# A change to a kernel

A Trainium2 kernel in raw Bass. Each change is traced through the code before it is run; then its result is given, and at the end why.

## The inputs

From the reference program:

~~~python
D_MODEL = 1024
BATCH = 1
SEQ = 512
DEPTH = 2
N_MIXERS = 2
PLE_DIM = 256
ATT_HEADS = 16
ATT_HEAD_DIM = 64
ATT_WIDTH = ATT_HEADS * ATT_HEAD_DIM
QUERY_BLOCK = 128
REC_HEADS = 8
REC_KEY_DIM = 128
REC_VAL_DIM = 128
REC_WIDTH = REC_HEADS * REC_KEY_DIM
REC_VWIDTH = REC_HEADS * REC_VAL_DIM
CHUNK = 64
N_ATT_LAYERS = (DEPTH + 1) // 2
N_REC_LAYERS = DEPTH // 2
EPS = 1e-6
DEPTH_2 = 1
HEAD_DIM = 64
N_HEADS_A = 8
N_HEADS_B = 8
WIDTH_A = N_HEADS_A * HEAD_DIM
WIDTH_B = N_HEADS_B * HEAD_DIM
ROPE_DIM = HEAD_DIM // 4
ROPE_THETA = 500000.0
IDX_HEADS = 8
IDX_DIM = 64
TOPK_MAX = 256
BLOCK_Q = 128
D_FF = 4 * D_MODEL
IN_SPLITS = (WIDTH_A, WIDTH_A, WIDTH_A,
             WIDTH_B, WIDTH_B, WIDTH_B,
             IDX_HEADS * IDX_DIM, IDX_DIM,
             IDX_HEADS,
             D_MODEL, D_MODEL)
IN_COLS = sum(IN_SPLITS)
_drawn_inputs = setup_inputs
def setup_inputs(seed=0):
    out = dict(first_inputs(seed))
    for name, value in second_inputs(seed + 1).items():
        if name != "x":
            out[name + "_2"] = value
    return out
def setup_inputs(seed=0):
    import zlib
    import numpy as np
    out = dict(_drawn_inputs(seed))
    spreads = {}
    factors = {'b_ada_2': 4.807, 'g_post_mix_2': 3.677, 'g_pre_ffn_2': 3.712, 'g_post_ffn_2': 3.82}
    for name, (base, spread) in spreads.items():
        noise = np.random.default_rng([zlib.crc32(name.encode()), seed]).standard_normal(out[name].shape)
        drawn = base * np.exp(spread * noise) if base else spread * noise
        out[name] = __import__('jax').numpy.asarray(drawn.astype(out[name].dtype))
    for name, factor in factors.items():
        out[name] = (out[name] * factor).astype(out[name].dtype)
    return out
~~~

## The kernel

This version passes the check below. Parts that the changes do not touch are left out, as marked.

~~~python
from contextlib import ExitStack
import numpy as np
import concourse.bass as bass
from concourse import mybir
P = 128
T = 512
TT = T // P
D = 1024
KT = D // P
G = 512
HD = 64
NEG = -3.0e38
# ... lines 13 to 15 left out
STK_STEPS = 12
# ... lines 17 to 37 left out
TV = "DDDDAADDADDAA"
# ... lines 39 to 44 left out
STAGES = [
    ("tv0", "AAAA", 2, 0, 0), ("v0", "AAAA", 2, 0, 0), ("fl0", "A", 0, 0, 0), ("q0", "A" * 8, 4, 0, 0), ("ka0", "AAAA", 2, 0, 0),
    ("kb0", "AAAAA", 2, 0, 0), ("ada_c", "A", 0, 0, 0), ("g0", "", 4, 0, 0),
# ... lines 48 to 54 stand in the diff
]
OUT2 = (0, 1, 2, 5)
BASE, WHO, _at = {}, "", [0, 0, 0, 0]
for _name, _who, *_use in STAGES:
    BASE[_name] = tuple(_at)
# ... lines 60 to 68 left out
PRODUCTS = [("B11", "A11", 1), ("T1", "S1", 5), ("B22", "S4", 3), ("T3", "S3", 7), ("B21", "A12", 2), ("T2", "S2", 6), ("T4", "A22", 4)]
LAST_OF_K0, LAST_OF_K1 = 2 * 3 + 1, 2 * 4 + 1
def tiles_done(step):
# ... lines 72 to 77 stand in the diff
    return sum(dense[:t + 2]) // KT
class Chain:
    def __init__(self, eng, sem):
        self.eng, self.sem, self.n = eng, sem, 0
    def mark(self, ins):
        self.n += 1
        ins.then_inc(self.sem, 1)
    def wait(self):
        self.eng.wait_ge(self.sem, self.n)
    def after(self, ins):
        self.mark(ins)
        self.wait()
def build(nc, a):
    ctx = ExitStack()
    with ctx:
# ... lines 93 to 100 left out
        slot = {x: slots[:, 4096 * j:4096 * j + 4096] for j, x in enumerate("ABCD")}
        feat = {x: slot[x][:, :].rearrange("p (k t) -> p k t", k=KT) for x in "ABCD"}
        tok = {x: slot[x][:, :].rearrange("p (t d) -> p t d", t=TT) for x in "ABCD"}
        xh, xl = sb("xh", [P, KT, T], F32R), sb("xl", [P, KT, T], F32R)
        y_at = nc.sbuf_base
        yh = sb("yh", [P, KT, T], F32R)
        yl_at = nc.sbuf_base
        yl = sb("yl", [P, KT, T], F32R)
# ... lines 109 to 121 left out
        ev = sb("ev", [P, 4, T])
        grow_at = nc.sbuf_base
        grow = sb("gain_row", [P, D])
        mask_at = nc.sbuf_base
        mask = sb("causal_mask", [P, T])
        ident = sb("ident", [P, P])
        small = sb("small_columns", [P, P + KT])
        gain0 = small[:, P:P + KT]
        modc, c_col = small[:, 0:48], small[:, 48:56]
        g_mix, g_post_mix, g_ffn, g_post_ffn = (small[:, 56 + 8 * j:64 + 8 * j] for j in range(4))
# ... lines 132 to 138 stand in the diff
        stat = sb("stat", [P, 64])
        stat2 = sb("stat2", [P, 32])
        sel_neg = sb("head_select_neg", [P, 16], F32R)
        m8 = sb("max8", [P, 8])
# ... lines 143 to 149 stand in the diff
        wki_l = nc.alloc_sbuf_tensor_at("w_ki_lo", [P, KT, P], F32R, offset=at["B"] + 8192)
        ki_raw = feat["A"][:, 7, :]
        idx_r = [feat["B"][:, j, :] for j in range(4)]
        x_cols = feat["D"]
        ada_w = [wk[:, 0:4, :], wk[:, 4:8, :], wl[:, 0:4, :]]
        ada_acc = [wl[:, j, :] for j in range(4, 8)] + [ev[:, j, :] for j in range(4)] + [wl[:, j, :] for j in range(4, 8)]
        ada_rows = ada_acc[0]
        msum = stat2[:, 0:32]
        p_cols = slot["C"][:, 0:1024].rearrange("p (k t) -> p k t", k=2)
        junk = [slot["C"][:, 2048 + D * j:3072 + D * j] for j in range(2)]
        mod_rows = slot["C"][0:48, 1024:1152]
        p_h = nc.alloc_sbuf_tensor_at("p_hi", [P, 2, T], F32R, offset=at["D"])
        p_l = nc.alloc_sbuf_tensor_at("p_lo", [P, 2, T], F32R, offset=at["D"] + 4096)
        g_row, s_row = slot["B"][:, 0:D], slot["B"][:, D:2 * D]
        g_row3, s_row3 = slot["A"][:, 0:D], slot["A"][:, D:2 * D]
        wfl = slot["B"][:, 3 * D:4 * D].rearrange("p (k n) -> p k n", k=KT)
# ... lines 166 to 199 left out
            return wk[:, 6 + tile, :] if tile < 2 else feat["A"][:, tile - 2, :]
# ... lines 201 to 212 left out
        ps = ctx.enter_context(nc.psum_tensor("banks", [P, 8, 512], F32))
        w_landed = [sem(f"w_landed{s}") for s in range(SLOTS)]
        w_split, w_ready, w_free = sem("w_split"), sem("w_ready"), sem("w_free")
        bank_full, free = sem("bank_full"), {"A": sem("free_act"), "D": sem("free_dve")}
        ev_free, hi_done = sem("ev_free"), sem("hi_done")
# ... lines 218 to 221 left out
        def sg(name):
            if name not in S:
                S[name] = sem(name)
            return S[name]
        def emptied(n):
            return free[WHO[n]], WHO[:n + 1].count(WHO[n])
        def cols(w, c0, n=G, k0=0, kn=4):
# ... lines 229 to 240 left out
        def by_bank(c, n):
            released[c] = (bank_full, n + 1)
# ... lines 243 to 251 left out
        def by_out_and_ple(l):
# ... lines 253 to 258 left out
            by_bank(BASE[f"pg{l}"][1] + 3, gate_bank(l, 7))
        def by_values(name):
            by_count(BASE[name][1])
            by_bank(BASE[name][1] + 1, BASE[name][0] + TV_V[3])
# ... lines 263 to 266 left out
        by_bank(BASE["kb0"][1] + 1, BASE["kb0"][0] + 4)
# ... lines 268 to 271 left out
        by_groups("fq1", 4)
        by_tiles("g1")
        by_out_and_ple(1)
# ... lines 275 to 281 stand in the diff
        by_tiles("gb2")
        for g in range(4):
            by_bank(BASE["merge2"][1] + g, BASE["merge2"][0] + 4 * g + 3)
        by_groups("outa2", 1)
        by_count(BASE["outb2"][1])
        by_bank(BASE["outb2"][1] + 1, out_bank(2, 3))
        by_count(BASE["norm3"][1])
        by_bank(BASE["norm3"][1] + 1, BASE["norm3"][0] + 9)
        n, c = BASE["ffn"][0], BASE["ffn"][1]
        for i in range(1, 9):
            if i < 8:
                by_group(c, n)
                by_bank(c + 2, n + 4 + LAST_OF_K0)
                by_bank(c + 3, n + 4 + LAST_OF_K1)
                n, c = n + 18, c + 4
            else:
                for g in range(2):
                    by_bank(c + g, n + 4 * g + 3)
# ... lines 300 to 303 left out
        def _(sp):
# ... lines 305 to 318 left out
            def load_beside(w, c0):
                for t in range(4):
                    s = slot_of()
                    sp.dma_start(beside_r[s], cols(w, c0 + t * 256, 256, kn=KT)).then_inc(w_landed[s], 16)
# ... lines 323 to 354 left out
            sp.wait_ge(bank_full, BASE["outb0"][0] + 4)
# ... lines 356 to 397 left out
        def _(pool):
            for c in range(BASE["ffn"][1]):
# ... lines 400 to 405 left out
                if c == BASE["norm3"][1] + 1:
                    for k in range(4):
                        pool.wait_ge(sg("n3_hi"), k + 1)
                        ins = pool.tensor_tensor(wlo[s][:, k, :], raw[s][:, k, :], wh[s][:, k, :].bitcast(F32), ALU.subtract)
# ... lines 410 to 414 left out
                for k in range(kn):
                    ins = pool.tensor_tensor(wlo[s][:, k, :], raw[s][:, k, :], wh[s][:, k, :].bitcast(F32), ALU.subtract)
                ins.then_inc(w_ready, 1)
            rounded, c = [BASE["ffn"][1] - 2], BASE["ffn"][1]
            def whole_chunk(c):
# ... lines 420 to 422 left out
                for k in range(4):
                    ins = pool.tensor_tensor(wlo[s][:, k, :], raw[s][:, k, :], wh[s][:, k, :].bitcast(F32), ALU.subtract)
                ins.then_inc(w_ready, 1)
            def low_of_b(s, n, rounds, made):
                pool.wait_ge(w_split, rounded[0] + rounds)
                pool.wait_ge(sg("t_made"), made)
                for k in range(2):
                    ins = pool.tensor_tensor(by_k_l[s][:, k, n, :], by_k_r[s][:, k, n, :], by_k_h[s][:, k, n, :].bitcast(F32), ALU.subtract)
                ins.then_inc(w_ready, 1)
            def low_of_t(j, rounds, dst, made):
                pool.wait_ge(w_split, rounded[0] + rounds)
                pool.wait_ge(sg("t_made"), made)
                for k in range(2):
                    ins = pool.tensor_tensor(dst[:, k, :], t_raw[j][:, k, :], t_high[j][:, k, :].bitcast(F32), ALU.subtract)
# ... lines 437 to 454 left out
        def _(pe):
            def wait_bank(n):
                if n >= 8:
                    pe.wait_ge(*emptied(n - 8))
            def bank(n):
                return ps[:, n % 8, :]
# ... lines 461 to 471 left out
            def group(n, c, feature_major, act_h=xh, act_l=xl, a0=0, chunks=2, kn=4, ready=None, tile_ready=None, between=None, lows_done=None, skipped=0, gap=0):
                for ch in range(chunks):
                    pe.wait_ge(w_ready, (c - 2 if lows_done is None else lows_done) + ch + 1)
                    for m in range(4):
                        at_bank = n + m + (gap if m else 0)
                        if ch == 0:
                            wait_bank(at_bank)
                            if tile_ready:
                                pe.wait_ge(*tile_ready(m))
                        for k in range(kn):
                            if ready and m == 0:
                                pe.wait_ge(ready[0], ready[1] + 4 * ch + k + 1)
                            mm = three(bank(at_bank), (c + ch) % SLOTS, k, act_h, act_l, a0 + 4 * ch + k, m,
                                       feature_major, ch == 0 and k == 0, ch == chunks - 1 and k == kn - 1)
                        if ch == chunks - 1:
                            mm.then_inc(bank_full, 1 if m else 1 + skipped)
                        elif m == 3:
                            mm.then_inc(w_free, 1)
                        if between:
                            between(ch, m)
# ... lines 492 to 511 left out
            def groups(name, count, kinds, skip=0, **kw):
                n0, c0 = BASE[name][0] + 4 * skip, BASE[name][1] + 2 * skip
# ... lines 514 to 526 left out
            def norm_and_values(name, ready):
                n0, c, _, _ = BASE[name]
# ... lines 529 to 572 left out
            def attention(x, pairs, bias, side, dense, probs, turned, q_of, k_of, v_of, ahead=None):
# ... lines 574 to 576 left out
                def scores(t):
# ... lines 578 to 580 left out
                    for q, c in ATT_ROWS[r]:
                        kw = (q + 1) * P
                        for e, out in enumerate(score_banks(t, c, kw)):
                            hs = slice(HD * e, HD * e + HD)
# ... lines 585 to 589 left out
                def biases(t, q, c):
                    i, r = divmod(t, 3)
                    kw = (q + 1) * P
                    for e, out in enumerate(score_banks(t, c, kw)):
                        hs = slice(HD * e, HD * e + HD)
# ... lines 595 to 674 left out
            def modulation_rows(ch, m):
                n = BASE["ada_r"][0]
                if ch == 1 and m == 0:
# ... lines 678 to 683 left out
                    mm.then_inc(bank_full, 1)
            groups("kb0", 1, True, between=modulation_rows, gap=1)
            n = BASE["ada_c"][0]
            pe.wait_ge(*emptied(BASE["ada_r"][0]))
# ... lines 688 to 691 left out
            mm.then_inc(bank_full, 1)
# ... lines 693 to 696 left out
            def out_and_ple(l):
                groups(f"outa{l}", 1, False, act_h=yh, act_l=yl, ready=(sg("rec_split" if l else "fox_split"), 0),
                       tile_ready=None if l else lambda m: (sg("fox_out"), 8 if m == 3 else 7),
# ... lines 700 to 702 left out
                if l == 1:
# ... lines 704 to 706 left out
                    pe.transpose(bank(n)[:, 0:P], small[:, 0:P], ident[:, :]).then_inc(bank_full, 3)
                groups(f"outb{l}", 1, False, act_h=yh, act_l=yl, skipped=0 if l else 2)
                n0, c0, _, _ = BASE[f"mid{l}"]
                pe.wait_ge(*emptied(BASE[f"pt{l}"][0] + 1))
# ... lines 711 to 744 left out
            pe.drain().then_inc(bank_full, 1)
            n = BASE["outa1"][0]
            pe.wait_ge(*emptied(n - 5))
            pe.sem_inc(sg("rec_full"), 2)
            for i in range(4):
# ... lines 750 to 752 left out
                for s in range(8):
                    if (i, s) == (0, 1):
                        pe.wait_ge(*emptied(n - 2))
                        pe.wait_ge(*emptied(n - 1))
# ... lines 757 to 806 left out
            norm_and_values("tv2", sg("tv2_xn"))
            def permuted(n, m, matrix, src):
                pe.wait_ge(*emptied(m))
                wait_bank(n)
                pe.matmul(bank(n), matrix, src, start=True, stop=True).then_inc(bank_full, 1)
            n, c, _, _ = BASE["qi2"]
            group(n, c, True)
            wait_bank(n + 4)
            pe.wait_ge(sg("ki_split"), 1)
            for k in range(KT):
                pe.matmul(bank(n + 4), wki_h[:, k, :], xh[:, k, :], start=k == 0, stop=False)
                pe.matmul(bank(n + 4), wki_h[:, k, :], xl[:, k, :], start=False, stop=False)
# ... lines 819 to 836 stand in the diff
                        pe.wait_ge(w_ready, c + (ch - 1))
                    for k in range(4):
                        mm = three(bank(n), (c + ch) % SLOTS, k, xh, xl, 4 * ch + k, m, False, ch == 0 and k == 0, ch == 1 and k == 3)
# ... lines 840 to 860 stand in the diff
                    pe.wait_ge(sg("stk_sigmoids"), 2 * (t - 1))
                for q, c in STK_ROWS[r]:
                    for e in range(2):
                        hs = slice(HD * e, HD * e + HD)
                        mm = pe.matmul(ps[:, 2 * (t % 2) + e, c:c + (q + 1) * P], feat["D"][hs, i, q * P:q * P + P],
                                       feat["D"][hs, 4 + i, 0:(q + 1) * P], start=True, stop=True)
                        if (q, c) == STK_ROWS[r][-1]:
                            mm.then_inc(sg("stk_z"), 1)
            def stick_turns(t):
                pe.wait_ge(sg("stk_att"), t + 1)
                for e in range(2):
                    for c in range(0, STK_COLS[t % 3], P):
                        tr = pe.transpose(ps[:, 4 + e, c:c + P], stk_att[t % 3][:, e, c:c + P], ident[:, :])
                tr.then_inc(sg("stk_turned"), 1)
            def stick_output(t):
                i, r = divmod(t, 3)
                if r == 0:
                    pe.wait_ge(*((sg("top_out"), 4) if i == 0 else (sg("stk_out"), i)))
                pe.wait_ge(sg("stk_moved"), t + 1)
# ... lines 880 to 888 left out
            def stick_beside(units):
                for _ in range(units):
# ... lines 891 to 895 left out
            attention("top", 4, False, "ga2", TOP_DENSE, top_s, top_p, lambda i: feat["B"][:, i, :], lambda i: feat["B"][:, 4 + i, :],
                      lambda j, hd: tok["C"][:, j, HD * hd:HD * hd + HD], ahead=first_scores)
            stick_beside(STK_AHEAD)
            for t in range(STK_STEPS):
                if t > 0:
                    stick_output(t - 1)
                if t + 2 < STK_STEPS:
                    stick_scores(t + 2)
                stick_beside(STK_DENSE[t][0])
                stick_turns(t)
# ... lines 906 to 916 stand in the diff
            group_by_halves(BASE["outb2"][0], BASE["outb2"][1], xh, xl, last=out_bank(2, 3), ahead_of_last=lambda: turn_rows(0))
            n0, c, _, _ = BASE["norm3"]
            turn_rows(1)
            def half_of(half, m, ch):
                cut, s, w = slice(2 * half * P, 2 * half * P + 2 * P), (c + ch) % SLOTS, slice(m * P, m * P + P)
                out = bank(n0 + 6 + m)[:, cut]
# ... lines 923 to 927 left out
            pe.wait_ge(*emptied(turned_rows(1) + 1))
# ... lines 929 to 934 left out
            pe.wait_ge(*emptied(turned_rows(3) + 1))
            for ch in range(2):
                for m in range(4):
                    mm = half_of(1, m, ch)
                    if ch == 1:
                        mm.then_inc(bank_full, 1)
                    elif m == 3:
                        mm.then_inc(w_free, 1)
            n, c, _, _ = BASE["ffn"]
# ... lines 944 to 951 left out
            for i in range(1, 9):
                if i < 8:
                    group(n, c, True, lows_done=ready)
                    n, c, ready = n + 4, c + 2, ready + 2
                    pe.wait_ge(ev_free, u0 + 4 * i + 4)
                    for j, (w_name, y_name, _) in enumerate(PRODUCTS):
# ... lines 958 to 962 left out
                        for m in range(2):
# ... lines 964 to 969 left out
                            mm.then_inc(bank_full, 1)
                    n, c, ready = n + 14, c + 2, ready + 6
                else:
                    pe.wait_ge(ev_free, u0 + 4 * i + 4)
# ... lines 974 to 976 left out
        def _(act):
            A = Chain(act, act_self)
# ... lines 979 to 986 left out
            def high_after(name, d=0):
                high(BASE[name][1] + d + 2)
            def empty(n, dst, func=ACT.Copy, **kw):
                act.wait_ge(bank_full, n + 1)
                act.activation(dst, ps[:, n % 8, :], func, **kw).then_inc(free["A"], 1)
            def empty_to_ev(n, u, func=ACT.Copy, **kw):
                act.wait_ge(ev_free, u + 1)
                empty(n, ev[:, u % 4, :], func, **kw)
            squares = []
            def square(name, src, total, to=None):
# ... lines 997 to 1000 left out
                act.activation(to, src, ACT.Square, scale=1.0 / 32.0, accum_out=total).then_inc(sg(name + "_squared"), 1)
# ... lines 1002 to 1005 left out
            def root(name, dst, x, bias):
                act.wait_ge(*squares[-1])
                act.activation(dst, x, ACT.Sqrt, bias=bias).then_inc(sg(name + "_root"), 1)
            def square_of_bank(name, n, total):
                act.wait_ge(bank_full, n + 1)
                square(name, ps[:, n % 8, :], total)
            def turned(name, n, t):
                for b in range(2):
                    act.wait_ge(bank_full, n + b + 1)
# ... lines 1015 to 1037 left out
            def out_and_ple(l):
# ... lines 1039 to 1041 left out
                if l == 1:
                    act.wait_ge(sg("post0"), TT)
                    act.dma_start(grow[:, :], a["norm_post"][1].partition_broadcast(P)).then_inc(sg("gain_row_in"), 16)
# ... lines 1045 to 1080 left out
                n0, _, u0, _ = BASE[f"pg{l}"]
# ... lines 1082 to 1113 left out
            def attention(x, pairs, side, dense, probs, turned, emptied, first_tile_early=False, ahead_of_last=None):
# ... lines 1115 to 1134 left out
                for t in range(steps):
# ... lines 1136 to 1139 left out
                    act.activation(turned[:, :, 0:w], ps[:, 4:6, 0:w], ACT.Copy).then_inc(sg(x + "_evac"), 1)
# ... lines 1141 to 1146 left out
            def gate_of_fox(tile):
                g, th = feat["A"][:, tile, :], feat["B"][:, tile, :]
                act.wait_ge(sg("g0_full"), tile + 1)
                act.activation(g, ps[:, 7, :], ACT.Copy, scale=0.5).then_inc(sg("g0_free"), 1)
# ... lines 1151 to 1155 left out
            for k in range(KT):
                act.wait_ge(sg(f"first_in{k if k < 2 else k // 2 + 1}"), 32 if k % 4 < 2 else 16)
                act.activation(xh[:, k, :], x_cols[:, k, :], ACT.Copy, scale=gain0[:, k:k + 1]).then_inc(sg("first_hi"), 1)
# ... lines 1159 to 1162 left out
            act.dma_start(ident[:, :], a["c_ident"]).then_inc(const_in, 16)
            A.after(act.activation(stat[:, 40:48], c_col, ACT.Silu))
            act.sem_inc(sg("c_silu"), 1)
            act.dma_start(wfl, a["c_w_fl"].rearrange("p (k n) -> p k n", k=KT)).then_inc(sg("fl_in"), 16)
            act.dma_start(mask[:, :], a["c_mask"]).then_inc(late_in, 16)
            act.dma_start(grow[:, :], a["norm_post"][0].partition_broadcast(P)).then_inc(sg("gain_row_in"), 16)
# ... lines 1169 to 1185 left out
            act.wait_ge(*emptied(n))
# ... lines 1187 to 1200 left out
            act.wait_ge(bank_full, n + 1)
            act.activation(msum.rearrange("p (i c) -> p c i", c=4), ps[:, n % 8, 0:32].rearrange("p (c i) -> p c i", c=4), ACT.Copy)\
               .then_inc(free["A"], 1)
            high_after("kb0", 1)
            act.sem_inc(sg("g0_free"), 1)
# ... lines 1206 to 1210 left out
            n0, _, u0, _ = BASE["fq1"]
# ... lines 1212 to 1219 left out
            act.dma_start(ev[:, 0, 0:192], a["c_levels"]).then_inc(const_in, 16)
# ... lines 1221 to 1223 left out
            act.sem_inc(sg("g1_free"), 1)
# ... lines 1225 to 1233 left out
            for i in range(4):
# ... lines 1235 to 1256 left out
                act.activation(r, r, ACT.Sqrt, bias=eps, scale=1.0 / P).then_inc(sg("o_root"), 1)
# ... lines 1258 to 1261 left out
                for e in range(2):
                    for j in range(TT):
                        ins = act.activation(tok["D"][:, j, (2 * i + e) * P:(2 * i + e + 1) * P], ps[:, 3 + e, j * P:j * P + P],
                                             ACT.Copy, scale=stat2[:, i * 8 + 4 * e + j:i * 8 + 4 * e + j + 1])
                    ins.then_inc(sg("rec_out"), 1)
            out_and_ple(1)
# ... lines 1268 to 1343 stand in the diff
            act.preload_act_table_set("natural_log_exp_and_others")
            def stick_sigmoid(t, of_z):
                w = STK_COLS[t % 3]
                dst = stk_att[t % 3] if of_z else stk_rest(t)
                act.wait_ge(sg("stk_masked"), t + 1)
                act.activation(dst[:, :, 0:w], ps[:, 2 * (t % 2):2 * (t % 2) + 2, 0:w], ACT.Sigmoid, scale=1.0 if of_z else -1.0)\
                   .then_inc(sg("stk_sigmoids"), 1)
# ... lines 1351 to 1357 left out
            act.sem_inc(sg("gb2_free"), 1)
# ... lines 1359 to 1367 left out
            for t in range(STK_STEPS):
# ... lines 1369 to 1376 left out
                act.activation(stk_turned[:, :, 0:w], ps[:, 4:6, 0:w], ACT.Copy).then_inc(sg("stk_moved"), 1)
# ... lines 1378 to 1387 left out
            n0, _, u0, _ = BASE["merge2"]
            for g in range(4):
                if g == 1:
                    act.wait_ge(sg("gb2_free"), 9)
# ... lines 1392 to 1399 left out
            act.wait_ge(sg("stk_out"), 4)
            act.dma_start(grow[:, :], mods.ap()[2].partition_broadcast(P)).then_inc(sg("gain_row_in"), 16)
# ... lines 1402 to 1435 left out
            act.sem_inc(w_split, 1)
# ... lines 1437 to 1441 left out
            act.dma_start(grow[:, :], mods.ap()[5].partition_broadcast(P)).then_inc(sg("gain_row_in"), 16)
            n, c, u, _ = BASE["norm3"]
# ... lines 1444 to 1447 left out
            n, c, u, _ = BASE["ffn"]
# ... lines 1449 to 1457 left out
            def high_of_y(i):
# ... lines 1459 to 1461 left out
                act.activation(right, ev[:, 2:4, :], ACT.Copy).then_inc(sg("y_hi"), 1)
                act.activation(left, ev[:, 0:2, 0:2 * P], ACT.Copy).then_inc(sg("y_hi"), 1)
# ... lines 1464 to 1493 left out
        def _(dve):
# ... lines 1495 to 1524 left out
                V.mark(dve.tensor_tensor(tok["D"][:, t, cut], h[:, t, cut], g[:, cut], ALU.mult))
# ... lines 1526 to 1538 left out
                    dve.tensor_tensor(tok["B"][:, m, 0:G], ps[:, (n + m) % 8, :], grow[:, 0:G], ALU.mult).then_inc(free["D"], 1)
# ... lines 1540 to 1542 left out
                V.mark(dve.tensor_tensor(tok["B"][:, m, G:D], ps[:, n % 8, :], grow[:, G:D], ALU.mult))
# ... lines 1544 to 1548 left out
                dve.scalar_tensor_tensor(out=h[:, m, :], in0=tok["B"][:, m, :], scalar=stat[:, 12 + m:13 + m], in1=h[:, m, :],
                                         op0=ALU.mult, op1=ALU.add).then_inc(sg(f"post{l}"), 1)
# ... lines 1551 to 1553 left out
            def out_and_ple(l):
                first_half(l)
                dve.wait_ge(sg("p_hi"), l + 1)
                dve.tensor_tensor(p_l[:, :, :], p_cols, p_h[:, :, :].bitcast(F32), ALU.subtract).then_inc(free["D"], 2)
# ... lines 1558 to 1561 left out
                n0, _, u0, _ = BASE[f"pg{l}"]
                name = f"tv{l + 1}"
                g, s_ = g_row, s_row if l else None
                def add_gated(m):
# ... lines 1566 to 1568 left out
                    hh = h[:, t, half * G:half * G + G]
                    V.after(dve.tensor_tensor(e, e, tok["A"][:, t, half * G:half * G + G], ALU.mult))
# ... lines 1571 to 1612 left out
            def attention(x, pairs, strip, probs, output, ahead, gate=None, split=None):
                steps = 3 * pairs
                def maxima(t):
                    for e in range(2):
                        dve.wait_ge(sg(x + "_scores"), 2 * t + (e + 1))
                        for q, c in ATT_ROWS[t % 3]:
                            kw, k = (q + 1) * P, 2 * q + e
# ... lines 1620 to 1722 left out
            dve.sem_inc(sg("fl_split"), 1)
# ... lines 1724 to 1728 left out
            V.wait()
# ... lines 1730 to 1733 left out
            for m in range(TT):
                x, x_h, x_l = (y[:, 4:8, m * P:m * P + P] for y in (x_cols, xh, xl))
                dve.wait_ge(bank_full, BASE["v0"][0] + m + 1)
# ... lines 1737 to 1758 left out
            dve.wait_ge(*emptied(BASE["ada_c"][0]))
            modulation_columns(0, 32, msum)
            n0, _, u0, _ = BASE["fq1"]
            for m in range(8):
                dve.wait_ge(*emptied(n0 + m))
                e = ev[:, (u0 + m) % 4, :]
                V.mark(dve.tensor_scalar(feat["B"][:, m, :], e, lbc[:, 0, m:m + 1], lbc[:, 1, m:m + 1], ALU.mult, ALU.add))
                V.after(dve.tensor_scalar(feat["C"][:, m, :], e, lbc[:, 5, m:m + 1], lbc[:, 0, m:m + 1], ALU.mult, ALU.add))
                dve.sem_inc(ev_free, 1)
# ... lines 1768 to 1773 left out
                dve.sem_inc(sg("f_ready"), 1)
# ... lines 1775 to 1780 left out
            dve.sem_inc(free["D"], 1)
            dve.sem_inc(sg("r_cleared"), 1)
# ... lines 1783 to 1791 left out
                dve.scalar_tensor_tensor(out=feat["B"][:, k, :], in0=ps[:, b, :], scalar=ocol[:, 0:1], in1=gate1(k),
                                         op0=ALU.mult, op1=ALU.mult).then_inc(sg("o_gated"), 1)
            def split_output(k):
                dve.wait_ge(sg("o_gated"), k + 1)
                V.after(dve.tensor_copy(yh[:, k, :], feat["B"][:, k, :]))
                dve.tensor_tensor(yl[:, k, :], feat["B"][:, k, :], yh[:, k, :].bitcast(F32), ALU.subtract).then_inc(sg("rec_split"), 1)
            for i in range(4):
# ... lines 1799 to 1802 left out
                        dve.tensor_tensor(q_[e], q_[e], feat["B"][:, 2 * i + e, :], ALU.mult).then_inc(sg("lev_qk"), 1)
# ... lines 1804 to 1829 left out
                for e in range(2):
                    dve.wait_ge(sg("state_add"), 2 * i + (e + 1))
                    for j in range(TT - 1):
# ... lines 1833 to 1839 left out
                        dve.sem_inc(sg("state"), 1)
# ... lines 1841 to 1845 left out
            for k in range(4, 6):
                split_output(k)
            for e in range(2):
# ... lines 1849 to 1888 stand in the diff
                strip, w = isc[:, KOFF[q]:KOFF[q] + kw], tw[:, 0:kw]
                for r in range(first, last):
                    V.after(dve.max(m8[:, :], w if r else strip))
# ... lines 1892 to 1895 left out
                e = eq[:, 0:kw]
# ... lines 1897 to 1901 left out
                V.after(dve.scalar_tensor_tensor(out=e, in0=strip, scalar=stat[:, 25:26], in1=e, op0=ALU.is_le, op1=ALU.mult))
                V.after(dve.tensor_tensor(w, w, e, ALU.add))
# ... lines 1904 to 1923 stand in the diff
                    stick_mask(0)
                    stick_mask(1)
# ... lines 1926 to 1932 left out
            def stick_products(t):
                w, rest = STK_COLS[t % 3], stk_rest(t)
                dve.wait_ge(sg("stk_sigmoids"), 2 * t + 2)
                for e in range(2):
                    for q, c in STK_ROWS[t % 3]:
# ... lines 1938 to 1940 left out
                        V.mark(dve.tensor_tensor_scan(x, x, x, 1.0, ALU.mult, ALU.bypass))
                V.wait()
# ... lines 1943 to 1945 left out
            def stick_split(i):
                dve.wait_ge(sg("stk_o"), i + 1)
                V.after(dve.tensor_copy(yh[:, i + 4, :], ps[:, 6, :]))
                dve.tensor_tensor(yl[:, i + 4, :], ps[:, 6, :], yh[:, i + 4, :].bitcast(F32), ALU.subtract)\
                   .then_inc(sg("stk_out"), 1)
            for t in range(STK_STEPS):
# ... lines 1952 to 1957 left out
                if t == STK_STEPS - 2:
                    dve.wait_ge(sg("gb2_free"), 3)
                    for j in range(2):
                        dve.tensor_copy(feat["D"][:, 3 + 4 * j, :], ev[:, j, :]).then_inc(sg("gb2_moved"), 1)
            stick_split(3)
            n0, _, u0, s0 = BASE["merge2"]
            for g in range(4):
                for m in range(4):
                    k = 4 * (g // 2) + m
                    dve.wait_ge(*emptied(n0 + 4 * g + m))
# ... lines 1968 to 1972 left out
                        V.after(dve.tensor_tensor(e, e, feat["D"][:, GATE_B[k], :], ALU.mult))
# ... lines 1974 to 1976 left out
                    dve.sem_inc(ev_free, 1)
# ... lines 1978 to 1993 left out
            def squared_relu(n, u):
                for m in range(4):
                    dve.wait_ge(*emptied(n + m))
                    e = ev[:, (u + m) % 4, :]
                    V.mark(dve.tensor_tensor(e, e, e, ALU.mult))
                V.wait()
            def sums_of_y():
# ... lines 2001 to 2004 left out
                V.wait()
                V.after(dve.tensor_tensor(s2, s1, left[:, :, 0:2 * P], ALU.subtract))
                V.after(dve.tensor_tensor(s4, right[:, :, 0:2 * P], s2, ALU.subtract))
                dve.sem_inc(sg("sums_made"), 1)
            def lows_of_y(i):
# ... lines 2010 to 2012 left out
                V.wait()
                dve.sem_inc(ev_free, 4)
            def landed(c):
                dve.wait_ge(w_landed[c % SLOTS], 16 * (c // SLOTS + 1))
            def t_made(ins):
                V.after(ins)
                dve.sem_inc(sg("t_made"), 1)
            squared_relu(n + 6, BASE["norm3"][2])
            n, c, u, s = BASE["ffn"]
            for i in range(1, 8):
# ... lines 2023 to 2034 left out
                if i == 7:
                    dve.sem_inc(sg("sums_made"), 1)
# ... lines 2037 to 2039 left out
                for j, (_, _, p) in enumerate(PRODUCTS):
                    for m in range(2):
                        b, x = n + 2 * j + m, product_sum(p, m)
                        dve.wait_ge(bank_full, b + 1)
                        if i == 1:
                            ins = dve.tensor_copy(x, ps[:, b % 8, :])
                        else:
                            ins = dve.tensor_tensor(x, x, ps[:, b % 8, :], ALU.add)
                        V.mark(ins)
                        dve.wait_ge(dve_self, V.n)
                        dve.sem_inc(free["D"], 1)
                    if i == 7 and 1 <= j < 5:
                        dve.wait_ge(sg("y_hi"), 3 * 7 + j)
                        dve.tensor_tensor(xl[:, j - 1, :], ev[:, j - 1, :], xh[:, j - 1, :].bitcast(F32), ALU.subtract).then_inc(ev_free, 1)
# ... lines 2054 to 2069 left out
                dve.tensor_tensor(y, y, ps[:, (n + m) % 8, :], ALU.add).then_inc(free["D"], 1)
# ... lines 2071 to 2073 left out
                V.after(dve.tensor_tensor(tok["D"][:, t, 0:G], tok["B"][:, t, 0:G], grow[:, 0:G], ALU.mult))
# ... lines 2075 to 2078 left out
                dve.tensor_tensor(y, y, ps[:, (n + m) % 8, :], ALU.add).then_inc(free["D"], 1)
                dve.wait_ge(*emptied(n + m))
                V.mark(dve.tensor_tensor(tok["D"][:, t, G:D], y, grow[:, G:D], ALU.mult))
                dve.wait_ge(sg("post3_root"), t + 1)
                V.after(dve.reciprocal(stat[:, 12 + t:13 + t], stat[:, 12 + t:13 + t]))
                dve.scalar_tensor_tensor(out=h[:, t, :], in0=tok["D"][:, t, :], scalar=stat[:, 12 + t:13 + t], in1=h[:, t, :],
                                         op0=ALU.mult, op1=ALU.add).then_inc(sg("final"), 1)
def constants():
# ... lines 2087 to 2101 left out
    fcos, fsin, perm = np.ones((P, T), np.float32), np.zeros((P, T), np.float32), np.zeros((P, 3, P), np.float32)
# ... lines 2103 to 2146 left out
~~~

## The check

Each version is built for the chip and then run in the instruction-level simulator with its race detector on. The run must end, and the outputs must be finite and agree with the reference within bounds. A version can fail by a data race, a semaphore race, a deadlock, NaN or inf, wrong values, a read of memory that it has not written, or a refusal by the build. The simulator fills memory that was never written with NaN and refuses most reads of bytes that still belong to an earlier tile.

## Change 1, to the kernel above

~~~diff
--- before.py
+++ after.py
@@ -48,7 +48,7 @@
     *out_stages(0, []),
     ("tv1", TV, 2, 0, 0), ("v1", "AAAA", 2, 0, 0), ("fq1", "A" * 16, 8, 8, 0), ("ada_l", "D", 0, 0, 0), ("g1", "", 4, 0, 0),
     *out_stages(1, [("modt", "A", 0, 0, 0)]),
-    ("tv2", TV, 2, 0, 0), ("qi2", "AAAAAAADDDAA", 2, 4, 0), ("vb2", "AAAAAAA" * 4, 2, 0, 0), ("qka2", "A" * 8, 4, 0, 0),
+    ("tv2", TV, 2, 0, 0), ("qi2", "AAAAADDD", 2, 0, 0), ("vb2", "AAAAAAA" * 4, 2, 0, 0), ("qka2", "A" * 8, 4, 0, 0),
     ("b2", "A" * 8, 4, 0, 0), ("ga2", "", 4, 0, 0), ("gb2", "", 4, 0, 0), ("merge2", "A" * 16, 4, 16, 8),
     ("outa2", "DDDD", 2, 0, 0), ("outb2", "DDDDDD", 2, 0, 0), ("norm3", "DDDDDDAAAA", 2, 4, 0),
     ("ffn", ("AAAA" + "D" * 14) * 7 + "D" * 8, 30, 28, 0),
@@ -72,6 +72,10 @@
     return (STK_AHEAD + sum(a + b for a, b in STK_DENSE[:step + 1])) // KT
 def gate_bank(l, m):
     return BASE[f"tv{l + 1}"][0] + TV_G if m == 7 else BASE[f"pg{l}"][0] + m
+def values_bank(m):
+    return BASE["vb2"][0] + (0, 1, 8, 15)[m]
+def index_bank(m, j):
+    return BASE["vb2"][0] + (2, 9, 16, 22)[m] + j
 def rows_of_steps(t):
     return 8 * (t // 3) + ATT_COUNT[t % 3]
 def tiles_behind(dense, t):
@@ -132,7 +136,7 @@
         lb_in = small[:, 88:104].rearrange("p (l k) -> p l k", l=2)
         ocol, bfc, sel, eps = small[:, 104:105], small[:, 105:106], small[:, 106:122], small[:, 122:123]
         mods = nc.dram_tensor("mod_rows", (6, D), F32)
-        straight, swapped, turned_by_rope = (nc.dram_tensor(x, (2, P, T), F32) for x in ("rope_straight", "rope_swapped", "rope_turned"))
+        straight, swapped, turned_by_rope = (nc.dram_tensor(x, (3, P, T), F32) for x in ("rope_straight", "rope_swapped", "rope_turned"))
         def rows_of_heads(x, g, hh, f, n):
             return x.ap()[g].rearrange("(m e f) t -> e f m t", e=2, f=16)[hh, f:f + n]
         lbc = sb("lb_cols", [P, 6, KT])
@@ -143,7 +147,7 @@
         one_in_32 = sb("one_in_32", [P, 34])
         perm = slot["D"][:, 3072:3200]
         rope = [slot["D"][:, 2048:2560], slot["D"][:, 2560:3072]]
-        rope_rows = [slot["D"][:, 3584:4096], slot["A"][:, 0:T]]
+        rope_rows = [slot["D"][:, 3584:4096], grow[:, 512:1024]]
         dup, perm_dup = slot["D"][:, 3200:3328], slot["D"][:, 3328:3456]
         wki = slot["B"][:, 2 * D:3 * D].rearrange("p (k n) -> p k n", k=KT)
         wki_h = nc.alloc_sbuf_tensor_at("w_ki_hi", [P, KT, P], F32R, offset=at["B"] + 12288)
@@ -275,7 +279,7 @@
         by_values("tv2")
         by_groups("qi2", 1)
         by_count(BASE["vb2"][1])
-        by_bank(BASE["vb2"][1] + 1, BASE["vb2"][0] + 21)
+        by_bank(BASE["vb2"][1] + 1, values_bank(3))
         by_groups("qka2", 2)
         by_groups("b2", 2)
         by_tiles("ga2")
@@ -819,18 +823,15 @@
                 mm = pe.matmul(bank(n + 4), wki_l[:, k, :], xh[:, k, :], start=False, stop=k == KT - 1)
             mm.then_inc(bank_full, 1)
             pe.wait_ge(sg("rope_in"), 48)
-            permuted(n + 5, n, perm, ev[:, 0, :])
-            permuted(n + 6, n + 1, perm, ev[:, 1, :])
-            permuted(n + 7, n + 4, dup, ki_raw)
-            permuted(n + 8, n + 4, perm_dup, ki_raw)
-            wait_bank(n + 9)
+            permuted(n + 5, n + 4, dup, ki_raw)
+            permuted(n + 6, n + 4, perm_dup, ki_raw)
+            wait_bank(n + 7)
             for t in range(TT):
-                mm = pe.transpose(bank(n + 9)[:, t * P:t * P + P], ki_raw[:, t * P:t * P + P], ident[:, :])
+                mm = pe.transpose(bank(n + 7)[:, t * P:t * P + P], ki_raw[:, t * P:t * P + P], ident[:, :])
             mm.then_inc(bank_full, 1)
-            permuted(n + 10, n + 2, perm, ev[:, 2, :])
-            permuted(n + 11, n + 3, perm, ev[:, 3, :])
-            n, c, _, _ = BASE["vb2"]
-            for m in range(TT):
+            c = BASE["vb2"][1]
+            def values(m):
+                n = values_bank(m)
                 wait_bank(n)
                 for ch in range(2):
                     if m == 0:
@@ -840,21 +841,29 @@
                     if ch == 0 and m == TT - 1:
                         mm.then_inc(w_free, 1)
                 mm.then_inc(bank_full, 1)
-                pe.wait_ge(sg("roped"), 1)
-                pe.wait_ge(ev_free, BASE["qi2"][2] + 5 + m)
+            def index_scores(m):
                 for q in range(1, TT):
                     kw = (q + 1) * P
                     for e in range(2):
-                        wait_bank(n + 2 * q + e - 1)
+                        wait_bank(index_bank(m, 2 * q - 2 + e))
                     for e in range(2):
                         hs = slice(HD * e, HD * e + HD)
-                        pe.matmul(bank(n + 2 * q + e - 1)[:, 0:kw], feat["A"][hs, m, q * P:q * P + P], ki_raw[hs, 0:kw],
+                        pe.matmul(bank(index_bank(m, 2 * q - 2 + e))[:, 0:kw], feat["A"][hs, m, q * P:q * P + P], ki_raw[hs, 0:kw],
                                   start=True, stop=True).then_inc(bank_full, 1)
-                n += 7
+            values(0)
+            values(1)
+            pe.wait_ge(sg("roped"), 1)
+            pe.wait_ge(sg("rope_back"), 32)
+            index_scores(0)
+            values(2)
+            index_scores(1)
+            values(3)
+            index_scores(2)
+            index_scores(3)
             groups("qka2", 2, True)
             groups("b2", 2, True)
             all_banks_free("merge2")
-            pe.wait_ge(sg("rope_back"), 64)
+            pe.wait_ge(sg("rope_back"), 96)
             def stick_scores(t):
                 i, r = divmod(t, 3)
                 if t >= 2:
@@ -906,11 +915,12 @@
                 stick_beside(STK_DENSE[t][1])
             stick_output(STK_STEPS - 1)
             n0, c0, _, _ = BASE["merge2"]
-            def banks_of_stick(m):
-                return {5: (sg("stk_moved"), STK_STEPS), 6: (sg("stk_out"), 4), 7: (sg("gb2_free"), 9),
-                        0: (sg("stk_sigmoids"), 2 * STK_STEPS)}[(n0 + m) % 8]
+            def banks_of_stick(n):
+                b = n % 8
+                return (sg("stk_sigmoids"), 2 * STK_STEPS) if b < 4 else {4: (sg("stk_moved"), STK_STEPS), 5: (sg("stk_moved"), STK_STEPS),
+                                                                        6: (sg("stk_out"), 4), 7: (sg("gb2_free"), 9)}[b]
             for g in range(4):
-                group(n0 + 4 * g, c0 + g, True, act_h=yh, act_l=yl, a0=4 * (g % 2), chunks=1, tile_ready=banks_of_stick if g == 0 else None)
+                group(n0 + 4 * g, c0 + g, True, act_h=yh, act_l=yl, a0=4 * (g % 2), chunks=1, tile_ready=(lambda m: banks_of_stick(n0 + 4 * g + m)) if g < 2 else None)
             groups("outa2", 1, False, ready=(sg("merged"), 0))
             def turn_rows(t):
                 turn(turned_rows(t), t, tok["D"], (sg("norm3_xn"), t + 1))
@@ -1268,76 +1278,89 @@
             act.dma_start(rope[0], a["c_cos"]).then_inc(sg("rope_in"), 16)
             act.dma_start(rope[1], a["c_sin"]).then_inc(sg("rope_in"), 16)
             act.dma_start(slot["D"][:, 3072:3456], a["c_perm"]).then_inc(sg("rope_in"), 16)
+            act.dma_start(rope_rows[0], a["c_cos_rows"]).then_inc(sg("rope_in"), 16)
+            act.dma_start(rope_rows[1], a["c_sin_rows"]).then_inc(sg("rope_in"), 16)
+            def rope_tiles(g):
+                return feat["A"][:, 0:4, :] if g == 0 else feat["B"][:, 4 * g - 4:4 * g, :]
             def rope_out(g):
                 for hh in range(2):
-                    act.dma_start(rows_of_heads(straight, g, hh, 0, 16), feat["B"][HD * hh:HD * hh + 16, 4 * g:4 * g + 4, :])\
+                    act.dma_start(rows_of_heads(straight, g, hh, 0, 16), rope_tiles(g)[HD * hh:HD * hh + 16])\
                        .then_inc(sg("rope_out"), 16)
                     for f in (0, 8):
-                        act.dma_start(rows_of_heads(swapped, g, hh, f, 8), feat["B"][HD * hh + 8 - f:HD * hh + 16 - f, 4 * g:4 * g + 4, :])\
+                        act.dma_start(rows_of_heads(swapped, g, hh, f, 8), rope_tiles(g)[HD * hh + 8 - f:HD * hh + 16 - f])\
                            .then_inc(sg("rope_out"), 16)
             def rope_rows_back(g):
                 act.wait_ge(sg("rope_out"), 96 * (g + 1))
                 for j, x in enumerate((straight, swapped)):
-                    act.dma_start(ev[:, 2 * g + j, :], x.ap()[g]).then_inc(sg("rope_rows"), 16)
+                    act.dma_start(ev[:, 2 * (g % 2) + j, :], x.ap()[g]).then_inc(sg("rope_rows"), 16)
             def roped_out(g):
                 act.wait_ge(sg("roped"), g + 2)
-                act.dma_start(turned_by_rope.ap()[g], ev[:, 2 * g, :]).then_inc(sg("roped_out"), 16)
+                act.dma_start(turned_by_rope.ap()[g], ev[:, 2 * (g % 2), :]).then_inc(sg("roped_out"), 16)
             def roped_back(g):
                 act.wait_ge(sg("roped_out"), 16 * (g + 1))
                 for hh in range(2):
-                    act.dma_start(feat["B"][HD * hh:HD * hh + 16, 4 * g:4 * g + 4, :], rows_of_heads(turned_by_rope, g, hh, 0, 16))\
+                    act.dma_start(rope_tiles(g)[HD * hh:HD * hh + 16], rows_of_heads(turned_by_rope, g, hh, 0, 16))\
                        .then_inc(sg("rope_back"), 16)
             def rope_group(g, scale, between):
-                n = BASE["qka2"][0] + 4 * g
-                high_after("qka2", 2 * g)
+                n = BASE["qka2"][0] + 4 * g - 4
+                high_after("qka2", 2 * g - 2)
                 for m in range(4):
-                    empty(n + m, feat["B"][:, 4 * g + m, :], scale=scale)
+                    empty(n + m, feat["B"][:, 4 * g - 4 + m, :], scale=scale)
                     if m == 0:
                         between()
-                high_after("qka2", 2 * g + 1)
+                high_after("qka2", 2 * g - 1)
                 act.wait_ge(*emptied(n + 3))
                 rope_out(g)
-            n, _, u, _ = BASE["qi2"]
+            n = BASE["qi2"][0]
             high_after("qi2", 0)
             for m in range(4):
-                empty_to_ev(n + m, u + m)
+                empty(n + m, feat["A"][:, m, :])
+            act.wait_ge(*emptied(n + 3))
+            act.wait_ge(ev_free, BASE["qka2"][2] + 4)
+            rope_out(0)
             empty(n + 4, ki_raw)
+            rope_rows_back(0)
             high_after("qi2", 1)
-            for m, b in enumerate((5, 6, 10, 11)):
-                empty(n + b, feat["A"][:, m, :])
-            n = BASE["vb2"][0]
-            for m in range(TT):
-                empty(n + 7 * m, tok["C"][:, m, G:D])
-                if m == 1:
-                    high_after("vb2", 0)
+            roped_out(0)
+            roped_back(0)
+            def relu_scores(m):
                 for j in range(6):
                     b = 6 * m + j
                     if b >= 4:
                         act.wait_ge(sg("idx_acc"), b - 3)
-                    act.wait_ge(bank_full, n + 7 * m + j + 2)
+                    i = index_bank(m, j)
+                    act.wait_ge(bank_full, i + 1)
                     kw = (j // 2 + 2) * P
-                    act.activation(idx_r[b % 4][:, 0:kw], ps[:, (n + 7 * m + j + 1) % 8, 0:kw], ACT.Relu).then_inc(free["A"], 1)
+                    act.activation(idx_r[b % 4][:, 0:kw], ps[:, i % 8, 0:kw], ACT.Relu).then_inc(free["A"], 1)
+            def values_out(m):
+                empty(values_bank(m), tok["C"][:, m, G:D])
+            values_out(0)
+            values_out(1)
+            high_after("vb2", 0)
+            relu_scores(0)
+            values_out(2)
+            relu_scores(1)
+            values_out(3)
+            relu_scores(2)
+            relu_scores(3)
             high_after("vb2", 1)
             act.wait_ge(sg("idx_acc"), 24)
-            act.dma_start(rope_rows[0], a["c_cos_rows"]).then_inc(sg("rope_in"), 16)
-            act.dma_start(rope_rows[1], a["c_sin_rows"]).then_inc(sg("rope_in"), 16)
-            act.wait_ge(ev_free, BASE["qka2"][2] + 4)
-            rope_group(0, HD ** -0.5, lambda: None)
-            rope_group(1, 1.0, lambda: rope_rows_back(0))
-            roped_out(0)
+            rope_group(1, HD ** -0.5, lambda: None)
+            rope_group(2, 1.0, lambda: rope_rows_back(1))
+            roped_out(1)
             high_after("b2", 0)
             for m in range(4):
                 empty(BASE["b2"][0] + m, feat["D"][:, m, :], scale=HD ** -0.5)
                 if m == 0:
-                    roped_back(0)
-                    rope_rows_back(1)
+                    roped_back(1)
+                    rope_rows_back(2)
             high_after("b2", 1)
-            roped_out(1)
+            roped_out(2)
             high_after("b2", 2)
             for m in range(4):
                 empty(BASE["b2"][0] + 4 + m, feat["D"][:, 4 + m, :])
                 if m == 0:
-                    roped_back(1)
+                    roped_back(2)
             high_after("b2", 3)
             act.dma_start(strict_neg, a["c_strict"]).then_inc(const_in, 16)
             act.sem_inc(sg("ga2_free"), 1)
@@ -1849,40 +1872,36 @@
                 gate_output(3, e, (2, 5)[e])
                 split_output(6 + e)
             out_and_ple(1)
-            dve.wait_ge(sg("rope_in"), 48)
-            def rope_tile(n, u, dst):
-                dve.wait_ge(*emptied(n))
-                e = ev[:, u % 4, :]
-                V.mark(dve.tensor_tensor(dst, dst, rope[1], ALU.mult))
-                V.mark(dve.tensor_tensor(e, e, rope[0], ALU.mult))
-                V.wait()
-                V.after(dve.tensor_tensor(dst, dst, e, ALU.add))
-                dve.sem_inc(ev_free, 1)
-            n, _, u, _ = BASE["qi2"]
-            ki_sin, turned = feat["A"][:, 4, :], ps[:, (n + 9) % 8, :].rearrange("p (t c) -> p t c", t=TT)
-            dve.wait_ge(bank_full, n + 10)
-            V.mark(dve.tensor_tensor(ki_raw, ps[:, (n + 7) % 8, :], rope[0], ALU.mult))
-            V.mark(dve.tensor_tensor(ki_sin, ps[:, (n + 8) % 8, :], rope[1], ALU.mult))
+            dve.wait_ge(sg("rope_in"), 80)
+            n = BASE["qi2"][0]
+            ki_sin, turned = feat["A"][:, 4, :], ps[:, (n + 7) % 8, :].rearrange("p (t c) -> p t c", t=TT)
+            def rope_of_group(g):
+                r, w = ev[:, 2 * (g % 2), :], ev[:, 2 * (g % 2) + 1, :]
+                dve.wait_ge(sg("rope_rows"), 32 * (g + 1))
+                V.mark(dve.tensor_tensor(r, r, rope_rows[0], ALU.mult))
+                V.after(dve.tensor_tensor(w, w, rope_rows[1], ALU.mult))
+                dve.tensor_tensor(r, r, w, ALU.add).then_inc(sg("roped"), 1)
+            dve.wait_ge(bank_full, n + 8)
+            V.mark(dve.tensor_tensor(ki_raw, ps[:, (n + 5) % 8, :], rope[0], ALU.mult))
+            V.mark(dve.tensor_tensor(ki_sin, ps[:, (n + 6) % 8, :], rope[1], ALU.mult))
             V.after(dve.tensor_scalar(stat2[:, 0:32].rearrange("p (t h) -> p t h", t=TT), turned[:, :, 64:72], ISCALE, None, ALU.mult))
             dve.sem_inc(free["D"], 3)
             V.after(dve.tensor_tensor(ki_raw, ki_raw, ki_sin, ALU.add))
             dve.sem_inc(sg("roped"), 1)
+            rope_of_group(0)
             def index_sums(m):
                 for j in range(6):
                     b, q, hh = 6 * m + j, j // 2 + 1, 2 * m + j % 2
                     kw = (q + 1) * P
                     strip = isc[:, KOFF[q]:KOFF[q] + kw]
-                    dve.wait_ge(*emptied(BASE["vb2"][0] + 7 * m + j + 1))
+                    dve.wait_ge(*emptied(index_bank(m, j)))
                     V.after(dve.scalar_tensor_tensor(out=strip, in0=idx_r[b % 4][:, 0:kw],
                                                      scalar=stat2[:, 8 * q + hh:8 * q + hh + 1],
                                                      in1=mask[:, 384 - q * P:512] if hh == 0 else strip,
                                                      op0=ALU.mult, op1=ALU.add))
                     dve.sem_inc(sg("idx_acc"), 1)
-            for m, b in enumerate((5, 6, 10, 11)):
-                rope_tile(n + b, u + m, feat["A"][:, m, :])
-                if m > 0:
-                    index_sums(m - 1)
-            index_sums(3)
+            for m in range(TT):
+                index_sums(m)
             tw, eq = slot["A"][:, 1024:1536], slot["A"][:, 1536:2048]
             def choose(q, first=0, last=TOPK // 8):
                 kw = (q + 1) * P
@@ -1904,20 +1923,13 @@
                 V.after(dve.tensor_scalar(strip, w, 1.0, -NEG, ALU.subtract, ALU.mult))
             V.after(dve.tensor_copy(isc[:, 0:P], mask[:, 384:512]))
             choose(1)
-            def rope_of_group(g):
-                r, w = ev[:, 2 * g, :], ev[:, 2 * g + 1, :]
-                dve.wait_ge(sg("rope_rows"), 32 * (g + 1))
-                V.mark(dve.tensor_tensor(r, r, rope_rows[0], ALU.mult))
-                V.after(dve.tensor_tensor(w, w, rope_rows[1], ALU.mult))
-                dve.tensor_tensor(r, r, w, ALU.add).then_inc(sg("roped"), 1)
-            dve.wait_ge(sg("rope_in"), 80)
             choose(2)
-            rope_of_group(0)
+            rope_of_group(1)
             choose(3, 0, 12)
-            rope_of_group(1)
+            rope_of_group(2)
             choose(3, 12)
             dve.wait_ge(*emptied(BASE["merge2"][0] - 1))
-            dve.wait_ge(sg("rope_back"), 64)
+            dve.wait_ge(sg("rope_back"), 96)
             def last_strip(part):
                 if part == 3:
                     dve.wait_ge(const_in, 64)
~~~

### Trace

1. Hunks in diff order.
 - `STAGES`: `qi2` shrinks from 12 banks and 4 ev uses to `"AAAAADDD"` and 0 ev uses.
 - `values_bank` and `index_bank` give the bank order in `vb2`.
 - The three DRAM rope tensors grow from 2 to 3 groups.
 - `rope_rows[1]` moves from slot A to `grow[:, 512:1024]`.
 - The release of chunk `vb2`+1 names `values_bank(3)`.
 - PE: `permuted` on the four q tiles goes; ki uses banks n+5 to n+7; `values` and `index_scores` are interleaved; the `rope_back` waits become 32 and 96.
 - `banks_of_stick` covers g < 2.
 - ACT: five `rope_in` DMAs are issued together; the index queries become rope group 0 through DRAM.
 - DVE: `rope_tile` goes, `rope_of_group(0)` comes early, and the `rope_in` wait becomes 80.

2. Bank numbering of `vb2`. PE issues values(0)=0, values(1)=1, scores(0)=2..7, values(2)=8, scores(1)=9..14, values(3)=15, scores(2)=16..21, scores(3)=22..27. `values_bank` is (0,1,8,15) and `index_bank` starts at (2,9,16,22). Each index matmul and each last values matmul adds one to `bank_full`, so the count follows n. ACT empties in the same order: values 0, 1, relu 0, value 2, relu 1, value 3, relu 2, relu 3. `free["A"]` therefore matches `emptied`. Total 28, as `"AAAAAAA" * 4` says.

3. Banks of `qi2`. A empties 0..3 and ki at 4; DVE adds 3 to `free["D"]` for 5, 6, 7. PE fills 5 and 6 with `dup` and `perm_dup`, and 7 with the transposes. DVE waits `bank_full` n+8 and reads banks n+5, n+6, n+7. These agree.

4. Shift after `qi2`. Bank numbers fall by 4 and ev numbers by 4, so ev slots keep their residue and PSUM banks rotate by four. The old table for m = 0..3 covered banks 5, 6, 7, 0, so the old n0 % 8 was 5 and it is now 1. Group g = 0 uses banks 1..4: 1..3 wait `stk_sigmoids` 24 and 4 waits `stk_moved` 12. Group g = 1 uses 5, 6, 7, 0 with `stk_moved`, `stk_out`, `gb2_free` and `stk_sigmoids`. The lambda uses `g` while `group` runs, so late binding does no harm.

5. Is the ev ring free for `rope_rows_back(0)`? ACT waits `ev_free` at `BASE["qka2"][2] + 4`. A use u needs u+1, so u+4 means that every earlier use is released. The removed four uses took their four `sem_inc` with them, so the count still adds up.

6. Rope round trip, group 0. `rope_out(0)` issues 6 DMAs, 96 on `rope_out`, after `act.wait_ge(*emptied(n + 3))`. `rope_rows_back(0)` waits 96 and fills ev 0 and 1 with 32 on `rope_rows`. DVE waits 32, and `roped` goes 1 (ki) then 2. `roped_out(0)` waits 2, `roped_back(0)` waits 16, and its two DMAs give `rope_back` 32. PE waits exactly 32 before `index_scores(0)`; group 1's return comes only after the ReLUs of those scores, so nothing else can fill that 32.

7. Groups 1 and 2. Group 1 uses ev 2 and 3; group 2 reuses ev 0 and 1 after `roped_out(0)` was waited at 16 and `roped` reached 2. `rope_out` waits are 192 and 288, each reached before the next group's DMAs issue. `rope_rows` 64 and 96 likewise. The final `rope_back` 96 is three times 32. DRAM group index 2 fits the enlarged shape.

8. Deadlock question: does ACT block on PE before rounding what PE needs? `high_after("qi2", 1)` comes after `rope_rows_back(0)`, which waits only on DMAs. PE's ki banks need `emptied(n+4)`, which ACT has given before that wait. `roped_out(0)` needs DVE, which needs PE's banks n+5..n+7 and `rope_in` 80. No cycle appears.

9. `rope_in`. Before the change the printed ACT lines issued three DMAs (`c_cos`, `c_sin`, `c_perm`), 48 in all. The two row tables followed only after `act.wait_ge(sg("idx_acc"), 24)`, which lies behind PE's work. Now `c_cos_rows` and `c_sin_rows` are issued directly after the third, with `.then_inc(sg("rope_in"), 16)` each. DVE's wait became 80, the full total. PE's line stands as context: `pe.wait_ge(sg("rope_in"), 48)`.

10. Can another sum give 48? Five DMAs are in flight on one semaphore, total 80. The Trainium skill page on DMA says that each of up to 16 engines posts its own +1, that completion is not FIFO per issuing engine, and that two DMAs in flight on one semaphore can let a wait pass before the earlier one has fully landed. For example, 16 from `c_cos`, 16 from `c_cos_rows` and 16 from `c_sin_rows` meet 48 with `c_perm` not landed.

11. Does another wait cover it? After the 48, PE runs `permuted(n + 5, n + 4, dup, ki_raw)`, reading slot D 3200:3328, and `perm_dup` at 3328:3456, both written by the `c_perm` DMA. Between them stand only `emptied(n+4)`, an ACT activation count, and `wait_bank`. ACT has no printed wait on `rope_in`. DVE's 80 lies on another engine, and PE's first later wait on its results is `roped`, after both matmuls. The wait at 48 is left ambiguous, and the matmul operands have no other order after their load.

12. Remaining places. `grow[:, 512:1024]` is written before the mixer's later loads; the lines deciding the end of its earlier read by DVE are partly left out. The DMA into slot D 3584:4096 overlays part of `tok["D"]` t = 3, as `c_perm` already did; the covering wait before line 1268 is left out. `high_after("qka2", 2 * g - 2)` with g = 1, 2 gives offsets 0..3 as before.

13. Weighing: numbering, ev ring, round trips and the merge bank table hold. The unchanged PE wait of 48 on a semaphore that now has 80 in flight can be met by different increments. That is decided by the code's structure and not by timing. The forecast is a semaphore race at that wait, with a data race on `dup` as its consequence.

Verdict before the run: it fails with a semaphore race (chance of passing: 7 in 100).

### Result

The version failed with a semaphore race.

~~~text
SemaphoreRace: PE (I-5863) waits for semaphore $174 rope_in >= 48, which can be met by Activation (I-10589) (incremented it to 16), Activation (I-10590) (incremented it to 32), Activation (I-10591) (incremented it to 48) and also by Activation (I-10591) (incremented it to 48), Activation (I-10592) (incremented it to 64), Activation (I-10593) (incremented it to 80): on hardware the wait may pass after either.
~~~

## Trying a fix

Steps 9 to 11 found this: PE's wait for `rope_in` >= 48 can be met by I-10589 to I-10591 or, as the message counts, by I-10591 to I-10593. A repair must make PE wait for the whole sum of five loads, 80, as DVE already does.

~~~diff
--- before.py
+++ after.py
@@ -823,5 +823,5 @@
                 mm = pe.matmul(bank(n + 4), wki_l[:, k, :], xh[:, k, :], start=False, stop=k == KT - 1)
             mm.then_inc(bank_full, 1)
-            pe.wait_ge(sg("rope_in"), 48)
+            pe.wait_ge(sg("rope_in"), 80)
             permuted(n + 5, n + 4, dup, ki_raw)
             permuted(n + 6, n + 4, perm_dup, ki_raw)
~~~

At 80 every increment is counted, so `c_perm` has landed before `dup` and `perm_dup` are read. ACT issues the five loads in one run of printed lines before it needs PE's `qi2` banks, so the higher count closes no cycle. The remaining risk is a fault that the first one hid, most likely the load into `grow[:, 512:1024]`, whose earlier readers are partly left out, or the new order of banks in `vb2`. Chance of passing: 80 in 100.

The patched version failed with a data race.

~~~text
RaceCondition: Single-core race (core 0)
READ(yh) without proper synchronization with prior op WRITE(yh) which is DVE instruction #1152, but this READ is only synchronized with DVE instructions through #1149.
Prior Instruction I-13709 : DVE TensorCopy wait:S[stk_o]>=4 out=[dt.float32r@yh_set+3584:[[4096, 128], [1, 512]]] in=[dt.float32@banks_set+3072:[[4096, 128], [1, 512]]]  update:S[dve_self]++1
Current Instruction I-7386 :  PE Matmult out=[dt.float32@banks_set+2560:[[4096, 128], [1, 512]]] in=[dt.float32r@yh_set+3584:[[4096, 128], [1, 512]], dt.float32r@w_hi0_set+1536:[[2048, 128], [1, 128]]] start_tensor_calc=False stop_tensor_calc=False tile_size=(128, 128) tile_position=(0, 0) 
~~~

### A second try, on top of the first

The wait at 80 cured the first fault; the run now shows another that it hid. DVE's I-13709 in `stick_split(3)` waits for `stk_o` >= 4 and writes `yh` at 3584, tile 7. PE's I-7386 reads that tile into bank 5 (2560 = 5 x 512) with k = 3 of `w_hi0`: group g = 1, m = 0, `a0=4`. With n0 % 8 = 5, g = 0 took bank 6 and waited for `stk_out` 4 before g = 1. The smaller `qi2` makes it 1, so g = 0 covers banks 1 to 4, and bank 5 waits only for `stk_moved`. PE must count `stk_out` 4 before g = 1 reads tile 7. Bank 5's entry is waited for before its first matmul; tiles 4 to 6 are covered by `stick_output`, the later groups by PE's order.

~~~diff
--- before.py
+++ after.py
@@ -918,5 +918,5 @@
             def banks_of_stick(n):
                 b = n % 8
-                return (sg("stk_sigmoids"), 2 * STK_STEPS) if b < 4 else {4: (sg("stk_moved"), STK_STEPS), 5: (sg("stk_moved"), STK_STEPS),
+                return (sg("stk_sigmoids"), 2 * STK_STEPS) if b < 4 else {4: (sg("stk_moved"), STK_STEPS), 5: (sg("stk_out"), 4),
                                                                         6: (sg("stk_out"), 4), 7: (sg("gb2_free"), 9)}[b]
             for g in range(4):
~~~

The fourth `stk_out` follows the copy into `yh` and the subtraction into `yl`, so both halves of tile 7 are ordered. Bank 5 loses nothing: `stick_output(STK_STEPS - 1)` already waited for `stk_moved` at 12. DVE needs nothing from `merge2` to reach that increment, so no cycle is likely. What remains is another order that group 0 formerly supplied, such as reuse of `ev`, or the rotated banks after `merge2`. Chance of passing: 80 in 100.

The patched version passed the check.

The passing run confirms both lines: 80 ended the semaphore race, and bank 5's wait for `stk_out` 4 ended the race on `yh` (the patched version was not run on a chip). Both cure the ordering itself, and the change stays whole. Given up: the `dup` matmuls now also wait for the two row tables, which they do not read, and group 1's first products on tiles 4 to 6 wait for tile 7. The first try said that PE must wait for 80; that is too strong. The two row loads could also have a semaphore of their own, on which DVE waits at 32 beside `rope_in` at 48, and PE's 48 would again count every load on `rope_in` (not run).

## Why change 1 failed

An increment outside a wait's count is harmless if it is ordered after the wait, or after the increments that the wait counted; the message applies this rule. Before the change, `idx_acc` 24 put the row tables behind PE's wait, because that count needs PE's index scores. Afterwards neither order held for these two loads, which the change issues earlier.

The second fault has another rule: a wait that frees a bank may also be what orders an operand. `stk_out` guarded bank 6 and, by its place in group 0, the tiles that `stick_split` writes for group 1. Rotating the banks moved the wait past that reader.

A chip could be harmed by the first fault too: by the Trainium skill's DMA page, 48 can be reached with `c_perm` not fully landed, and the next matmuls read `dup` and `perm_dup` from it (not run).

The trace in hindsight. Steps 9 to 11 decided the first result. Step 13 is false where it says that the merge bank table holds, and step 4 missed why: it checked the banks but not the operands of group g = 1, which reads `yh[:, 4:8]` and `yl[:, 4:8]`. The first try's run then showed the race on tile 7 of `yh`; the matching read of `yl` has the same gap by the printed lines, though no run reported it. Step 10's set (`c_cos`, `c_cos_rows`, `c_sin_rows`) differs from the message's second set, but both are possible. The data race on `dup` in step 13 was not reported, and the patched version lacks it, since its wait is 80. Step 12 rested on left-out lines for the end of the `grow` reads and for slot D, and step 5 inferred the initial `ev_free` credit; the patched version's run reported no fault in either.

To carry over. When a change issues more DMAs on a semaphore before a wait that used to cover all of them, recount every wait on that semaphore on every engine: a wait below the total names which loads have landed only if each increment that it leaves out is ordered after the wait or after the increments that it counts. When it moves a wait to another bank, check also which operands that wait ordered.
